# A change to a kernel

A Trainium2 kernel in Tile. Each change is traced through the code before it is run; then its result is given, and at the end why.

## The inputs

From the reference program:

~~~python
D_MODEL = 2048
BATCH = 1
SEQ = 256
DEPTH = 2
N_A_LAYERS = DEPTH // 2
N_B_LAYERS = DEPTH - N_A_LAYERS
NORM_EPS = 1e-6
RWKV_HEAD_SIZE = 64
RWKV_HEADS = D_MODEL // RWKV_HEAD_SIZE
DECAY_LORA = 96
AAA_LORA = 96
MV_LORA = 64
GN_EPS = 64e-5
NSA_HEADS = 16
NSA_GROUPS = 4
NSA_REP = NSA_HEADS // NSA_GROUPS
NSA_HEAD_DIM = D_MODEL // NSA_HEADS
NSA_WIDTH = NSA_HEADS * NSA_HEAD_DIM
KV_WIDTH = NSA_GROUPS * NSA_HEAD_DIM
N_BRANCH = 3
CMP_BLOCK = 32
CMP_STRIDE = 16
CMP_HIDDEN = 256
SEL_BLOCK = 64
SEL_TOP_N = 16
WINDOW = 512
Q_BLOCK = 64
ROPE_DIM = NSA_HEAD_DIM // 4
ROPE_THETA = 500000.0
NEG_INF = -1e30
FORCE_BONUS = 1e4
kernel_name = 'hybrid_rwkv7_nsa_yoco'
_drawn_inputs = setup_inputs
def setup_inputs(seed: int = 0) -> dict:
    key = jax.random.key(seed)
    ks = jax.random.split(key, 32)
    D = D_MODEL
    na, nb = N_A_LAYERS, N_B_LAYERS
    nv = max(na - 1, 0)
    nrm = lambda i, shape, s: jax.random.normal(ks[i], shape, jnp.float32) * s
    return {
        'x': nrm(0, (BATCH, SEQ, D), 1.0),
        'a_norm_g': 1.0 + nrm(1, (na, D), 0.02),
        'a_mu': jax.random.uniform(ks[2], (na, 6, D), jnp.float32),
        'a_w_rkvz': nrm(3, (na, 4, D, D), D ** -0.5),
        'a_w0': jax.random.uniform(ks[4], (na, D), jnp.float32, minval=-6.0, maxval=0.0),
        'a_w1': nrm(5, (na, D, DECAY_LORA), D ** -0.5),
        'a_w2': nrm(6, (na, DECAY_LORA, D), 0.1 * DECAY_LORA ** -0.5),
        'a_a0': nrm(7, (na, D), 0.1),
        'a_a1': nrm(8, (na, D, AAA_LORA), D ** -0.5),
        'a_a2': nrm(9, (na, AAA_LORA, D), 0.1 * AAA_LORA ** -0.5),
        'a_v0': nrm(10, (nv, D), 0.1),
        'a_v1': nrm(11, (nv, D, MV_LORA), D ** -0.5),
        'a_v2': nrm(12, (nv, MV_LORA, D), 0.1 * MV_LORA ** -0.5),
        'a_k_k': 0.85 + nrm(13, (na, D), 0.02),
        'a_k_a': 1.0 + nrm(14, (na, D), 0.02),
        'a_r_k': nrm(15, (na, RWKV_HEADS, RWKV_HEAD_SIZE), 0.1),
        'a_ln_g': 1.0 + nrm(16, (na, D), 0.02),
        'a_ln_b': nrm(17, (na, D), 0.02),
        'a_w_o': nrm(18, (na, D, D), D ** -0.5),
        'kv_norm_g': 1.0 + nrm(19, (D,), 0.02),
        'kv_w': nrm(20, (D, 6 * KV_WIDTH), D ** -0.5),
        'cmp_pe': nrm(21, (2, CMP_BLOCK, NSA_HEAD_DIM), 0.1),
        'cmp_w1': nrm(22, (2, CMP_BLOCK * NSA_HEAD_DIM, CMP_HIDDEN), (CMP_BLOCK * NSA_HEAD_DIM) ** -0.5),
        'cmp_w2': nrm(23, (2, CMP_HIDDEN, NSA_HEAD_DIM), CMP_HIDDEN ** -0.5),
        'b_norm_g': 1.0 + nrm(24, (nb, D), 0.02),
        'b_w_in': nrm(25, (nb, D, 2 * NSA_WIDTH + N_BRANCH * NSA_HEADS), D ** -0.5),
        'b_gate_b': nrm(26, (nb, N_BRANCH * NSA_HEADS), 0.1),
        'b_w_o': nrm(27, (nb, NSA_WIDTH, D), NSA_WIDTH ** -0.5),
        'final_g': 1.0 + nrm(28, (D,), 0.02),
    }
def setup_inputs(seed=0):
    import zlib
    import numpy as np
    out = dict(_drawn_inputs(seed))
    spreads = {}
    factors = {'a_norm_g': 2.949,
     'a_w1': 8.0,
     'a_w2': 8.0,
     'a_a0': 2.905,
     'a_a1': 3.117,
     'a_a2': 3.094,
     'a_k_k': 8.0,
     'a_k_a': 5.961,
     'a_ln_g': 6.762,
     'a_ln_b': 6.572,
     'kv_norm_g': 8.0,
     'cmp_pe': 3.892,
     'b_norm_g': 8.0,
     'b_gate_b': 8.0,
     'final_g': 2.738}
    for name, (base, spread) in spreads.items():
        noise = np.random.default_rng([zlib.crc32(name.encode()), seed]).standard_normal(out[name].shape)
        drawn = base * np.exp(spread * noise) if base else spread * noise
        out[name] = jnp.asarray(drawn.astype(out[name].dtype))
    for name, factor in factors.items():
        out[name] = (out[name] * factor).astype(out[name].dtype)
    return out
~~~

## The kernel

This version passes the check below. Parts that the changes do not touch are left out, as marked.

~~~python
import math
from contextlib import ExitStack
import numpy as np
import concourse.bass as bass
import concourse.tile as tile
from concourse import mybir
from concourse._compat import with_exitstack
F32 = mybir.dt.float32
F32R = mybir.dt.float32r
AF = mybir.ActivationFunctionType
OP = mybir.AluOpType
AX = mybir.AxisListType
PSUM = bass.MemoryType.PSUM
T, D, NK = 256, 2048, 16
LORA = 96
CH = 64
NCH = T // CH
DECAY = math.exp(-0.5)
NEG = -1e30
NCMP = 15
# ... lines 21 to 23 left out
SCALE = 128 ** -0.5
def _layout():
    p = np.arange(128)
    q = np.arange(64)
    f = {}
    f["ident"] = np.eye(128)
    f["bo"] = (p[:, None] // 64 == np.arange(2)[None])
    f["mi"] = (p % 64)[:, None] <= q[None]
    f["mst"] = (p % 64)[:, None] < q[None]
    f["rst"] = np.tile((np.arange(T) % CH != 0)[None], (128, 1))
    half_d = 16
    inv = (np.float32(500000.0) ** (-np.arange(half_d, dtype=np.float32) / np.float32(half_d))).astype(np.float32)
    pos = (np.arange(2)[None] * 128 + p[:, None]).astype(np.float32)
    ang = (pos[:, :, None] * inv[None, None]).astype(np.float32)
    f["cos"] = np.cos(ang.astype(np.float64)).reshape(128, 32)
    f["sin"] = np.sin(ang.astype(np.float64)).reshape(128, 32)
    angc = ((16.0 * (p % NCMP) + 31.0).astype(np.float32)[:, None] * inv[None]).astype(np.float32)
    f["ccos"] = np.cos(angc.astype(np.float64))
    f["csin"] = np.sin(angc.astype(np.float64))
    f["caus"] = np.where(p[None] <= p[:, None], 0.0, NEG)
    tt = np.arange(2)[None] * 128 + p[:, None]
    cend = 16 * np.arange(NCMP) + 31
    vis = cend[None, None] <= tt[:, :, None]
    f["vis"] = np.where(vis | ~vis.any(-1, keepdims=True), 0.0, NEG).reshape(128, 2 * NCMP)
    f["anyv"] = vis.any(-1)
    f["vm"] = [[(r // 64 == i) and (r % 64 // 16 in rows) for i in range(2) for rows in ((0, 2), (1,))] for r in range(128)]
    cols, parts, off = {}, [], 0
    for k, v in f.items():
        v = np.asarray(v, np.float32)
        cols[k] = (off, v.shape[1])
        parts.append(v)
        off += v.shape[1]
    return cols, np.ascontiguousarray(np.concatenate(parts, 1))
COLS, BLOB = _layout()
RAWB, AHEAD, SPLB = 5, 3, 2
HS, HSK = 300, 4
W1D, CXG = 5, 1
KPO = 3
KLAG = 2
AUX = {2: ("B0",), 3: ("G",), 4: ("B1", "Y"), 7: ("A0",), 9: ("A1",), 10: ("T", "M2"), 11: ("M0", "M1")}
NORM = {1: ("nmr", "02"), 4: ("v", "b", "24"), 5: ("46",), 6: ("68",), 7: ("g",), 8: ("+", "z")}
FILLL = (3, 4, 4, 0, 0, 5, 4, 0, 4, 0, 4, 4)
PROLOGUE = ("R0", "R1", 6, "G", "B0", 4, "I", "Y", "B1", 2, "A0", 2, "A1", "M2", "M0", "M1", "V5", 2)
ZHOOK = 9
PACES, PACE, HOLD = (0.0, 1.8, 0.9, 0.9), [0.0], [False]
FILL = (3, 4, 4, 0, 0, 5, 4, 0, 4, 0, 4, 4)
FILLO, LASTFILL = 4, 36
QZ = (0, 25, 24, 1, 2, 23, 22, 21, 3, 20, 19, 18, 4, 17, 16, 15, 14, 13, 12, 11, 10)
SQG, XPG, W2G = 0, 1, 0
ZB = 8
KS, KD = 3, 3
WARM, PRE, KM, MEN = (11, 5, 4, 4), 4, 4, "vsgp"
QTB, QB, PB, TB, OGB, RPB = 1, 8, 3, 3, 1, 1
OLG, VLG = 1, 0
TAILB = 0
AB = dict(PF=(3,4))
OTG = 0
RPG = 0
THB = 0
APOOL = 3
PRI = dict(chPE=0, chE=100, srPE=0, srE=0, skPE=0, skE=0, stE=0, atPE=1000, atE=0, cpPE=0, w=0, mx=0)
DV, DW, DK, DZ, DT, DL, DRM = 2000.0, 1000.0, 1400.0, 1200.0, 1000.0, 8000.0, 1300.0
class Sched:
    def __init__(self):
        self.t = 0.0
        self.bg = []
    def add(self, gen):
        self.bg.append([gen, self.t, None])
    def pump(self):
        for it in list(self.bg):
            if it[1] > self.t:
                continue
            if it[2] is not None and not it[2]():
                continue
            it[2] = None
            try:
                r = next(it[0])
            except StopIteration:
                self.bg.remove(it)
                continue
            if callable(r):
# ... lines 105 to 125 left out
class Weights:
# ... lines 127 to 134 left out
    def add(self, ap, per, queue=True):
# ... lines 136 to 161 left out
    def low(self, n=99):
        while self.due and n:
            n -= 1
            lv, src, hv, eng = self.due.pop(0)
            eng.tensor_tensor(lv, src, hv.bitcast(F32), op=OP.subtract)
    def ensure(self, n):
        while self.split < min(n, len(self.order)):
# ... lines 169 to 174 left out
            src = self.raw[p][0][:, u * per:(u + 1) * per, :]
# ... lines 176 to 178 left out
            eng = self.nc.gpsimd if self.split in self.on_pool else self.nc.vector
            self.nc.scalar.activation(hv, src, AF.Copy)
            self.due.append((lv, src, hv, eng))
# ... lines 182 to 189 left out
def hybrid_kernel(ctx: ExitStack, tc: tile.TileContext, a: dict, out: bass.AP):
    nc = tc.nc
    V, S, G, PE = nc.vector, nc.scalar, nc.gpsimd, nc.tensor
    sch = Sched()
# ... lines 194 to 207 left out
    dram = ctx.enter_context(tc.tile_pool(name="dram", bufs=1, space=bass.MemoryType.DRAM))
# ... lines 209 to 216 left out
            pool.tile([128, 512 if kind == "bank" else 1024], F32, name=f"{kind}{n}", bufs=1)
# ... lines 218 to 226 left out
    vd = dram.tile([NK, 128, T], F32, name="vd")
    zd = dram.tile([NK, 128, T], F32, name="zd")
    def store_heads(d, nb, tt, t, eng):
        for i in range(2):
            dst = bass.AP(tensor=d.tensor, offset=d.offset + 4 * nb * 128 * T + (2 * tt + i) * CH,
                          ap=[[T, 64], [64 * T, 8], [1, 64]])
            eng.dma_start(dst, t[64 * i:64 * i + 64, :].rearrange("p (n d) -> p n d", d=64))
# ... lines 234 to 237 left out
    def by_rows(w, k0, nk, c0, cols):
        return w[k0 * 128:(k0 + nk) * 128, c0:c0 + cols].rearrange("(k p) c -> p k c", p=128)
    def rows(w, c0, cols, queue=True):
        return [u for k in range(0, NK, 2) for u in W.add(by_rows(w, k, 2, c0, cols), 1, queue)]
    def cols128(w, c0):
        for q in range(2):
            W.add(by_rows(w, 8 * q, 8, c0, 128), 4)
# ... lines 245 to 262 left out
    OSEQ = (("L", 0, 10), ("L", 10, 12), ("R", 0, 12), (1, 0, 12), ("L", 12, 14), ("R", 12, 14), (1, 12, 14), (2, 0, 14),
            ("L", 14, 16), ("R", 14, 16), (1, 14, 16), (2, 14, 16))
    ow = {nb: rows(a["a_w_o"][0], 512 * nb, 512, False) for nb in range(1, 4)}
    for n, side in enumerate("LR"):
        ow[side] = [u for k in range(0, NK, 4) for u in W.add(by_rows(a["a_w_o"][0], k, 4, 256 * n, 256), 2, False)]
    for nb, k0, k1 in OSEQ + ((3, 0, 16),):
        W.queue(ow[nb][k0 // 2:k1 // 2] if nb in ("L", "R") else ow[nb][k0:k1])
# ... lines 270 to 272 left out
    for j in range(2):
        rows(kvw, 512 * j, 512)
        w1 = [u for q in range(8) for u in W.add(by_rows(a["cmp_w1"][j], 4 * q, 4, 0, HID), 2, False)]
        for k, u in enumerate(rows(kvw, 1024 + 1024 * j, 512, False)):
# ... lines 277 to 279 left out
    for ph in QZ:
        if ph < 10:
            c0 = 128 * QB0[ph]
            rows(win, c0, 128 * QB0[ph - 1] - c0 if ph else 2096 - c0)
# ... lines 284 to 307 left out
    def load_x(tt, c0, c1):
        nc.sync.dma_start(xt[:, tt, c0:c1], a["x"][0, tt * 128:(tt + 1) * 128, c0:c1])
# ... lines 310 to 319 left out
    ident = C("ident")
# ... lines 321 to 340 left out
    def square(tt, c0, c1, i, eng):
        sl = xt[:, tt, c0:c1]
        if eng is S:
            S.activation(sq[:, :c1 - c0], sl, AF.Square, accum_out=ss[:, tt, i:i + 1])
        else:
            V.scalar_tensor_tensor(sqv[:, :c1 - c0], sl, 1.0, sl, op0=OP.mult, op1=OP.mult, accum_out=ss[:, tt, i:i + 1])
    def rstd0(tt):
        V.tensor_reduce(rs[:, tt, 0:1], ss[:, tt, :], axis=AX.X, op=OP.add)
# ... lines 349 to 368 left out
    def split_into(src, nm, k):
        h, l = ring(nm, k)
        S.activation(h, src, AF.Copy)
        V.tensor_tensor(l, src, h.bitcast(F32), op=OP.subtract)
# ... lines 373 to 380 left out
    def turn_x(kp):
        px = accp("tp")
        for tt in range(2):
            for i in range(2):
                PE.transpose(px[:, i * 256 + tt * 128:i * 256 + tt * 128 + 128],
                             xt[:, tt, (2 * kp + i) * 128:(2 * kp + i + 1) * 128], ident)
        return px
    warm = accp("warm")[:, :128]
    pp = accp("pp")
    def keep_warm(n, src=None):
        for _ in range(n):
            PE.matmul(warm, ones, ones if src is None else src, start=True, stop=True)
    def turn_half(px, tt, kp):
        for i in range(2):
            PE.transpose(px[kp][:, i * 256 + tt * 128:i * 256 + tt * 128 + 128],
                         xt[:, tt, (2 * kp + i) * 128:(2 * kp + i + 1) * 128], ident)
    def scale(tt, c0, c1):
        sl = xt[:, tt, c0:c1]
        V.tensor_scalar(sl, sl, rs[:, tt, 1:2], None, op0=OP.mult)
    def scale_s(tt, c0, c1):
        sl = xt[:, tt, c0:c1]
        S.activation(sl, sl, AF.Copy, scale=rs[:, tt, 1:2])
    def norm_x(k, px, eng):
        S.activation(xn[:, k, 1:], px, AF.Copy, scale=G_A[:, k:k + 1])
        eng.tensor_tensor(xx[:, k, :], xn[:, k, 0:T], xn[:, k, 1:], op=OP.subtract)
    startup = ExitStack()
    startup.enter_context(tc.manual_schedule(engines={dict(v=V, s=S, g=G, p=PE)[c].engine for c in MEN}))
    if True:
# ... lines 409 to 413 left out
        PE.transpose(pp[:, 0:128], prow[:, 0, :], ident)
# ... lines 415 to 422 left out
        scale(0, 0, 256)
# ... lines 424 to 432 left out
        def norm_half(tt):
            S.activation(xn[:, 0, 1 + 128 * tt:129 + 128 * tt], turned_x[0][:, 128 * tt:128 * tt + 128], AF.Copy, scale=G_A[:, 0:1])
# ... lines 435 to 448 left out
        scale(1, 0, 256)
# ... lines 450 to 466 left out
    def prep(kp):
        if kp == 2:
            banks(tp=(6,))
        px = turned_x[kp] if kp < 2 else turn_x(kp)
        for i in range(2) if kp else ():
            k = 2 * kp + i
            sl = px[:, i * 256:i * 256 + 256]
# ... lines 474 to 476 left out
    def prep_params():
        nc.sync.dma_start(cst[:, 128:], a["blob"][:, 128:])
        for n, v in enumerate((a["a_w0"][0], a["a_a0"][0], a["a_k_a"][0],
# ... lines 480 to 482 left out
        PE.transpose(pp[:, 0:128], prow[:, 1, :], ident)
# ... lines 484 to 489 left out
    def mixgen_v():
        yield lambda: "turned" in phase_done
        for k in range(2, NK):
# ... lines 493 to 500 left out
            if k == 3:
                for tt in range(2):
                    scale(tt, 1024, 1536)
# ... lines 504 to 558 left out
    def store_v(nb, ps):
        for tt in range(2):
            t = ph0.tile([128, 512], F32, name="vst", bufs=2)
            S.activation(t, ps[tt], AF.Copy)
            store_heads(vd, nb, tt, t, nc.sync)
    def phase_v():
        ps = [two() for _ in range(3)]
        lo = accp("lora")
        for q in range(4):
# ... lines 568 to 580 left out
            for i, nm in enumerate(("w", "a")):
# ... lines 582 to 593 left out
    def phase_z(nb):
        ps = two()
        yield from rows_block(ps, "z", 512)
        for tt in range(2):
            th = kph.tile([128, 512], F32, name="zth", bufs=2)
            S.activation(th, ps[tt], AF.Tanh, scale=0.5)
            S.activation(th, th, AF.Copy, scale=0.5, bias=0.5)
# ... lines 601 to 605 left out
    late = tc.alloc_tile_pool(name="late", bufs=1, side="right")
    kph = tc.alloc_tile_pool(name="kph", bufs=1)
    SPW = 512 + NCH * (CH + 1) + 256 + 256
# ... lines 609 to 619 left out
    c3 = lambda x: x.rearrange("p (c t) -> p c t", c=NCH)
    def stage_k(j):
        PE, V, S, G = Ranked(nc.tensor, "skPE"), Ranked(nc.vector, "skE"), Ranked(nc.scalar, "skE"), Ranked(nc.gpsimd, "skE")
# ... lines 623 to 626 left out
        BK = sp[:, 0:512].rearrange("p (c x t) -> p c x t", c=NCH, x=2)
        pp = sp[:, 512:512 + NCH * (CH + 1)].rearrange("p (c t) -> p c t", c=NCH)
        kr = sp[:, SPW - 512:SPW - 256]
        at = sp[:, SPW - 256:]
# ... lines 631 to 640 left out
        S.activation(sqk, pk, AF.Square, scale=KK[:, j:j + 1])
# ... lines 642 to 649 left out
        S.activation(thw, la[:, :256], AF.Tanh, scale=0.5, bias=W0H[:, j:j + 1])
        S.activation(tha, la[:, 256:], AF.Tanh, scale=0.5, bias=A0H[:, j:j + 1])
        V.tensor_scalar(sst, rn[:, 256:260].rearrange("p (a b) -> p a b", a=2), 1e-24, None, op0=OP.max)
        G.tensor_tensor(rnt, sst, half[:, 0:4].rearrange("p (a b) -> p a b", a=2), op=OP.pow)
        S.activation(thw, thw, AF.Copy, scale=0.5, bias=0.5)
# ... lines 655 to 660 left out
        for tt in range(2):
            PE.transpose(rn[:, tt * 128:(tt + 1) * 128], rnx[:, tt * 128:(tt + 1) * 128], ident)
        sch.t += 215
        G.memset(pp[:, :, 0:1], 1.0)
        S.activation(pp[:, :, 1:], c3(cum), AF.Exp, scale=-DECAY)
        pinv = tmp("pinv")
        S.activation(pinv, cum, AF.Exp, scale=DECAY)
        an, f = tmp("an"), tmp("f")
        S.activation(an, tha, AF.Copy, scale=-0.5, bias=-0.5)
        S.activation(f, tha, AF.Identity, scale=KAH[:, j:j + 1], bias=KAM[:, j:j + 1])
        V.tensor_tensor(f, ksb, f, op=OP.mult)
# ... lines 672 to 675 left out
        V.tensor_tensor(an, nk, an, op=OP.mult)
        S.activation(kr, f, AF.Copy, scale=RK[:, j:j + 1])
# ... lines 678 to 685 left out
        for c in range(NCH):
# ... lines 687 to 694 left out
        for odd in range(2):
            for q in range(2):
# ... lines 697 to 700 left out
                src = blocks[r0:r0 + 32].rearrange("p n (e s) -> p (n e) s", e=2) if q else blocks[r0:r0 + 32, :, 0:32]
                nc.sync.dma_start(dst, src)
# ... lines 703 to 712 left out
    def stage_t(b):
        PE, V, S, G = Ranked(nc.tensor, "stE"), Ranked(nc.vector, "stE"), Ranked(nc.scalar, "stE"), Ranked(nc.gpsimd, "stE")
        yield lambda: (8 * b + 7) in a1done and (b == 0 or "scan" in phase_done)
# ... lines 716 to 719 left out
        X = late.tile([128, 1024], F32, name="invX", bufs=1)
# ... lines 721 to 735 left out
        def view(t, r0, c0, n, step, rows, colsn, tr=False):
            base = t[:, r0, c0:c0 + 1]
            ap = [list(base.ap[0]), [step * 33, n], [32, rows], [1, colsn]]
            return bass.AP(tensor=base.tensor, offset=base.offset, ap=ap)
        for lv in (2, 4):
# ... lines 741 to 743 left out
            x = X[:, :n * lv * lv].rearrange("p (n i j) -> p n i j", n=n, i=lv)
            sh = [128, n, lv, lv]
            for k in range(lv):
                colA = view(A, lv, k, n, 2 * lv, lv, 1).to_broadcast(sh)
                rowT = view(Tm, k, 0, n, 2 * lv, 1, lv).to_broadcast(sh)
# ... lines 749 to 752 left out
            for k in range(lv):
                colT = view(Tm, lv, lv + k, n, 2 * lv, lv, 1).to_broadcast(sh)
# ... lines 755 to 759 left out
            V.tensor_copy(view(Tm, lv, 0, n, 2 * lv, lv, lv), m2)
        def dot(out, aa, bb, ni, nj, kk):
            x = X[:, :ni * nj * kk].rearrange("p (i j k) -> p i j k", i=ni, j=nj)
            m = 2 if b and ni * nj * kk > 512 else 1
            for i0, i1 in [(ni * n // m, ni * (n + 1) // m) for n in range(m)]:
# ... lines 765 to 772 left out
                V.tensor_reduce(out[:, i0:i1], x[:, i0:i1], axis=AX.X, op=OP.add)
# ... lines 774 to 777 left out
        for lv in (8, 16):
# ... lines 779 to 782 left out
            for g, o in enumerate(corner):
                turn(Tt[:, g * lv:g * lv + lv], Tm[:, o:o + lv, o:o + lv].rearrange("p k j -> p j k"))
            for g, o in enumerate(corner):
# ... lines 786 to 802 left out
    R = [slice(0, 64), slice(64, 128)]
    H = lambda x, h: R[h ^ x]
    NU = NK // 2
    Yb, SPL0 = [], []
    inverse = lambda d, u, q: bass.AP(tensor=d.tensor, offset=d.offset + (q * 64 + u // 2 * 8 + u % 2) * 1024,
                                      ap=[[32, 32], [2048, NCH], [1, 32]])
    slot = lambda c: c % 2 * 2 + c // 2
    def load_a(U, which="AT"):
        sch.require(lambda: "T" not in which or U // 4 in tdone)
        for x in range(2):
            for h in range(2):
                j, at = 2 * U + x, 64 * (h ^ x) + 32
                if "A" in which:
                    d = abdd[j // 8][1]
                    src = bass.AP(tensor=d.tensor, offset=d.offset + (j % 8 * 8 + h) * 2048, ap=[[32, 32], [4096, NCH], [1, 32]])
                    G.dma_start(A10[at:at + 32, x, :, 0:32], src)
                if "T" in which:
                    G.dma_start(T00[64 * h:64 * h + 32, x, :, 0:32], inverse(tnd[U // 4], (j % 8) * 2 + h, 0))
    def load_y(U, eng=G, qs=(1, 0)):
        sch.require(lambda: U // 4 in tdone)
        for q in qs:
            for x in range(2):
                for h in range(2):
                    at = 64 * (h ^ x) + 32 * q
                    eng.dma_start(Yb[U % 2][at:at + 32, x, :, 32 * q:32 * q + 32],
                                inverse(yvd[U // 4], ((2 * U + x) % 8) * 2 + h, q))
    def phase_z3():
        nonlocal A10, T00, vt, zt
        ps = two()
        for k in range(NK):
            yield from rows_step(ps, "z", k, W.get(), 512)
            used.add(("z", k))
            if k == ZHOOK:
                sch.require(lambda: len(a1done) == 16)
                kph.release()
                early = tc.alloc_tile_pool(name="early", bufs=1, side="right", reuse_waits="tile")
                early_pool.append(early)
                one = lambda name, shape: early.tile(shape, F32, name=name)
                SPL0.extend(one(f"spl0{x}", [128, SPW + 256]) for x in range(2))
                A10 = one("a10", [128, 2, NCH, 64])
                Yb.append(one("Yb0", [128, 2, NCH, 64]))
                T00, vt, zt = [one(n, [128, 2, NCH, 64]) for n in ("t00", "vt", "zt")]
                for t in (Yb[0], A10, T00):
                    G.memset(t, 0.0)
        for tt in range(2):
            th = (vt, zt)[tt].rearrange("p x c d -> p (x c d)")
            S.activation(th, ps[tt], AF.Tanh, scale=0.5)
            S.activation(th, th, AF.Copy, scale=0.5, bias=0.5)
            V.tensor_tensor(th, ps[tt], th, op=OP.mult)
            z3.append(th)
    for j in range(16):
        sch.add(stage_k(j))
    for b in range(2):
        sch.add(stage_t(b))
    for nm, i in ZK:
        sch.run((phase_z3() if i == 3 else phase_z(i)) if nm == "z" else phase_k(i))
    phase_done.update(("z", "k"))
    sch.require(lambda: "mixed" in phase_done and len(a1done) == 16)
    ph1.release()
    scan = tc.alloc_tile_pool(name="scan", bufs=1, reuse_waits="tile")
    psum.release()
    psum = open_psum((("bank", 0), ("bank", 1), ("pair", 2), ("pair", 0), ("pair", 1)))
    banks(acc=(0, 1))
    rps = [accp() for _ in range(2)]
# ... lines 867 to 873 stand in the diff
    BKT = [[one(f"bkt{i}{x}", [128, NCH - 1, 2, 64]) for x in range(2)] for i in range(2)]
    mb = one("mb", [128, 2, T])
    ones2 = one("ones2", [128, 2])
    PCH, PBK, OU, GY, GS, AT, XS, STA, SST, NRM = [{} for _ in range(10)]
    mm = dict(stop=True, skip_group_check=True)
    each = [(x, h) for x in range(2) for h in range(2)]
    in_order = ExitStack()
    in_order.enter_context(tc.manual_schedule(engines={e.engine for e in (PE, V, S, G, nc.sync)}))
    SPLIT = (0, 256, 512, 772, 1028, SPW)
    def load_spl(U, pieces=range(10)):
        if len(pieces) == 10:
            for x in range(2):
                nc.sync.dma_start(SPL[U % 2][x][:, :SPW], spd[2 * U + x])
            return
        for i in pieces:
            x, c0, c1 = i // 5, SPLIT[i % 5], SPLIT[i % 5 + 1]
            nc.sync.dma_start(SPL[U % 2][x][:, c0:c1], spd[2 * U + x][:, c0:c1])
# ... lines 891 to 897 stand in the diff
            for i, v in enumerate((a["a_ln_g"][0], a["a_ln_b"][0])):
                src = bass.AP(tensor=v.tensor, offset=v.offset + U * 256 + x * 128 + h * 64, ap=[[0, 64], [256, nu], [1, 64]])
                nc.sync.dma_start(gb[H(x, h), i, x:2 * nu:2], src)
    def load_rows(t, d, U):
        flat = t.rearrange("p x c d -> p x (c d)")
        nc.sync.dma_start(flat[:, 0], d[2 * U])
        for h in range(2):
            nc.sync.dma_start(flat[H(1, h), 1], d[2 * U + 1, R[h]])
    def parts(U, x):
        t = SPL[U % 2][x]
        return (t[:, 0:512].rearrange("p (c x t) -> p c x t", c=NCH, x=2),
                t[:, 512:512 + NCH * (CH + 1)].rearrange("p (c t) -> p c t", c=NCH),
                t[:, SPW - 512:SPW - 256],
                t[:, SPW - 256:].rearrange("p (x c t) -> p x c t", x=2, c=NCH))
    def scale_r(U, x):
        if x == 0:
            PCH[U] = scan.tile([128, 2, NCH], F32, name="pc", bufs=3)
        BK, pp, kr, ar = parts(U, x)
        pr = rps[x][:, 0:256]
        V.tensor_tensor(ar[:, 1], c3(pr), pp[:, :, 1:], op=OP.mult)
        V.tensor_tensor(mb[:, x], pr, kr, op=OP.mult)
        G.tensor_copy(PCH[U][:, x], pp[:, :, CH])
        G.tensor_tensor(ARS[U % 2][x], ar[:, :, 1:, :],
                        pp[:, None, 0:NCH - 1, CH:CH + 1].to_broadcast([128, 2, NCH - 1, CH]), op=OP.mult)
    def prep(step, U):
        if step == "G":
            GY[U] = pair_tile(2).rearrange("p (x c) -> p x c", x=2)
            gp = GY[U][:, :, 0:128].rearrange("p x (c t) -> p x c t", c=NCH)
            for c in range(NCH):
                for x, h in each:
                    PE.matmul(gp[R[h], x, c, :], A10[H(x, h), x, c, :], Yb[U % 2][H(x, h), x, c, 32:64], start=True, **mm)
            gs = scan.tile([128, 2, NCH, 32], F32, name="gs", bufs=1)
            S.activation(gs, gp, AF.Copy)
            GS[U] = gs
            sch.t += 550
        elif step == "Y":
            yp = GY[U][:, :, 128:256].rearrange("p x (c t) -> p x c t", c=NCH)
            for c in range(NCH):
                for x, h in each:
                    PE.matmul(yp[H(x, h), x, c, :], T00[R[h], x, c, :], GS[U][R[h], x, c, :], start=True, **mm)
            for h in range(2):
                lo = slice(64 * h, 64 * h + 32)
                S.activation(Yb[U % 2][lo, :, :, 32:64], yp[lo], AF.Copy)
            sch.t += 550
        elif step[0] == "B":
            x = int(step[1])
            BK = parts(U, x)[0]
            bt = rps[0] if U else PBK[1][:, 512 * x:512 * x + 512]
            for c in range(NCH - 1):
                PE.transpose(bt[:, c * 128:c * 128 + 128], BK[:, c].rearrange("p x t -> p (x t)"), ident)
            S.activation(BKT[U % 2][x], bt[:, :384].rearrange("p (c h k) -> p c h k", c=NCH - 1, h=2), AF.Copy)
            sch.t += 300
        elif step[0] == "A":
            x = int(step[1])
            if x == 0:
                AT[U] = (pair_tile(2), rps[1])
            both, m = AT[U]
            BK, pp, kr, ar = parts(U, x)
            for c in range(NCH):
                o = x * 256 + c * 64
                for e in range(2):
                    for h in range(2):
                        k = h ^ e
                        PE.matmul(both[R[k], h * 512 + o:h * 512 + o + 64], BK[R[h], c, k, :], ar[R[h], 1, c, :], start=True, **mm)
                for h in range(2):
                    PE.matmul(m[R[h], o:o + 64], BK[R[h], c, h, :], ar[R[h], 0, c, :], start=True, **mm)
            sch.t += 900
        else:
            both, m = AT[U]
            i = int(step[1])
# ... lines 968 to 995 stand in the diff
        elif p == 1:
# ... lines 997 to 1010 stand in the diff
                else:
                    V.tensor_tensor(nxt, SST[U][1], pS, op=OP.add)
                dec = None
                if c < NCH - 2:
                    dec = scan.tile([128, 2, 64], F32, name="sP", bufs=2)
                    for x in range(2):
                        S.activation(dec[:, x], nxt[:, x], AF.Copy, scale=PCH[U][:, x, c:c + 1])
                SST[U] = (nxt, dec)
            sch.t += 700
    def stats(U, c):
        if c == 0:
# ... lines 1022 to 1028 stand in the diff
            rg = scan.tile([128, 2, 4], F32, name="rg", bufs=2)
            NRM[U] = (rg, scan.tile([128, 2, 4], F32, name="nmr", bufs=2), scan.tile([128, 2, 4], F32, name="bon", bufs=2))
            OU[U] = scan.tile([128, 2, NCH, 64], F32, name="O", bufs=1)
            V.tensor_tensor(mv, sta[:, :, :, 1:3], sta[:, :, :, 4:6], op=OP.add)
            V.tensor_tensor(rg, sta[:, :, :, 1], sta[:, :, :, 4], op=OP.subtract)
            V.scalar_tensor_tensor(rg, rg, 16.0, rg, op0=OP.mult, op1=OP.mult)
# ... lines 1035 to 1041 stand in the diff
        wide = lambda i: gb[:, i, 2 * (U % 6) + xs.start:2 * (U % 6) + xs.stop, None, :].to_broadcast([128, xs.stop - xs.start, NCH, 64])
        if step == "nmr":
            V.scalar_tensor_tensor(nmr, mv[:, :, :, 0], -0.5, rg, op0=OP.mult, op1=OP.mult)
        elif step == "v":
            (V if U == NU - 1 else G).tensor_tensor(vt[:, xs], vt[:, xs], bon[:, xs, :, None].to_broadcast([128, xs.stop - xs.start, NCH, 64]), op=OP.mult)
        elif step == "b":
            (V if U == NU - 1 else G).tensor_tensor(vt[:, xs], vt[:, xs], wide(1), op=OP.add)
        elif step == "g":
            V.tensor_tensor(O[:, xs], O[:, xs], wide(0), op=OP.mult)
        elif step == "+":
            V.tensor_tensor(O[:, xs], O[:, xs], vt[:, xs], op=OP.add)
        elif step == "z":
            V.tensor_tensor(O[:, xs], O[:, xs], zt[:, xs], op=OP.mult)
# ... lines 1055 to 1061 stand in the diff
            for x, h in each:
                r = H(x, h)
                PE.matmul(yt[x][R[h], i * 64:i * 64 + 64], OU[U][r, x, i, :], ident[r, r], start=True, **mm)
        made = [ring("y", 2 * U + x) for x in range(2)]
        for x, (yh, yl) in enumerate(made):
            S.activation(yh, yt[x], AF.Copy)
            mixed[("y", 2 * U + x)] = (yh, yl)
        for x, (yh, yl) in enumerate(made):
            V.tensor_tensor(yl, yt[x], yh.bitcast(F32), op=OP.subtract)
        sch.t += 350
    ops = {}
    def half_step(o, k, wh, wl):
        mh, ml = need(("y", k))
        for tt in range(2):
            ts = slice(tt * 128, tt * 128 + 128)
            oo = o[:, tt * 256:tt * 256 + 256]
            kw = dict(skip_group_check=True)
            PE.matmul(oo, mh[:, ts], wh, start=k == 0 and tt == 0, stop=False, **kw)
            PE.matmul(oo, mh[:, ts], wl, start=False, stop=False, **kw)
            PE.matmul(oo, ml[:, ts], wh, start=False, stop=k == NK - 1, **kw)
            yield 3 * N256
    def o_part(nb, k0, k1):
        if nb not in ops:
            if nb in (1, 2):
                both = pair_tile(4 - 2 * nb)
                ops[nb] = [both[:, 512 * x:512 * x + 512] for x in range(2)]
            elif nb == 3:
                ops[nb] = [accp("acc") for _ in range(2)]
            else:
                ops[nb] = accp("acc")
        if nb in ("L", "R"):
            for k in range(k0, k1, 2):
                wh, wl = W.get()
                for i in range(2):
                    yield from half_step(ops[nb], k + i, wh[:, i, :], wl[:, i, :])
            if nb == "R" and 0 not in ops:
                ops[0] = [[ops[s][:, tt * 256:tt * 256 + 256] for s in "LR"] for tt in range(2)]
            return
        for k in range(k0, k1):
            yield from rows_step(ops[nb], "y", k, W.get(), 512)
    def stream():
        for j in range(NK):
            yield from cols_block("r", rps[j % 2][:, 0:256])
# ... lines 1105 to 1119 left out
    load_y(0, G, (1,))
    load_a(0, "A")
    fill(6)
    load_y(0, nc.sync, (0,))
    phase_done.add("scan")
    sch.pump()
    load_a(0, "T")
    load_v(0, G)
    fill(10)
    G.memset(ones2, 1.0)
    G.memset(Yb[1], 0.0)
    load_y(1)
    fill(8)
    load_spl(1)
    fill(8)
    PBK[1] = pair_tile(1)
    for step in PROLOGUE:
        if isinstance(step, int):
            fill(step)
        elif step[0] == "V":
            PACE[0] = 0.0
            for _ in range(int(step[1:])):
                sch.pump()
        elif step[0] == "R":
            scale_r(0, int(step[1]))
        elif step == "I":
            phase_done.add("inv")
            PACE[0] = PACES[0]
        else:
            prep(step, 0)
            if step == "Y":
                load_a(1)
    for U in range(NU):
        PBK[U] = pair_tile(U % 2)
        P = U - 1
        PACE[0] = PACES[min(U + 1, 3)]
        for v in range(12):
            HOLD[0] = U > 0 and v in (0, 1, 2, 11)
            phase(U, v // 3, v % 3)
            if v % 3 == 2:
                stats(U, v // 3)
            sch.pump()
            if v == 10 and U + 2 < NU:
                load_y(U + 2, qs=(1,))
            if v == 11:
                finish(U, "rg")
            if v == 0:
                if U and U + 1 < NU:
                    load_y(U + 1, qs=(0,))
                if U + 1 < NU:
                    load_v(U + 1)
            if U == 0 and v == 2:
                PACE[0] = 0.0
                for _ in range(9):
                    sch.pump()
                PACE[0] = PACES[1]
            if v < 10 and U + 2 < NU:
                load_spl(U + 2, (v,))
            if v == 1 and U + 1 < NU:
                scale_r(U + 1, 0)
            if v == 6 and U + 1 < NU:
                scale_r(U + 1, 1)
            if U:
                for step in NORM.get(v, ()):
                    finish(P, step)
            for step in AUX.get(v, ()):
                if step == "T":
                    if U:
                        turn_y(P)
                elif U + 1 < NU:
                    prep(step, U + 1)
            if v == 3 and U == 0:
                for tt in range(2):
                    store_heads(zd, 3, tt, z3[tt], G)
            if v > 7 and U == 0:
                load_gb(0, 6, each[v - 8:v - 7])
            if v == 10 and U in (2, 3, 4, 5):
                load_gb(6, 2, each[U - 2:U - 1])
            if v == 5 and U + 2 < NU:
                load_a(U + 2, "AT" if U != 2 else "A")
            if v == 8 and U == 2:
                load_a(U + 2, "T")
            if v == 8:
                load_rows(vt, vd, U)
            if v == 9:
                load_rows(zt, zd, U)
            fill(FILLO if U + 1 == NU else FILLL[v] if U + 2 == NU else FILL[v])
            sch.pump()
    U = NU - 1
    fill(6)
    finish(U, "nmr")
    halves = [slice(x, x + 1) for x in range(2)]
    for x in range(2):
        finish(U, ("04", "48")[x])
        for step in "vbg+z":
            if step == "g":
                fill(4)
            finish(U, step, halves[x])
# ... lines 1218 to 1227 left out
    def open_kv():
        nonlocal bp, kvp, xlp, ssh, rsh
        scan.release()
# ... lines 1231 to 1239 left out
    def rstd(ss, rs, tt):
        V.tensor_reduce(rs[:, tt, 0:1], ss[:, tt, :], axis=AX.X, op=OP.add)
        V.tensor_scalar(rs[:, tt, 0:1], rs[:, tt, 0:1], 1.0 / D, 1e-6, op0=OP.mult, op1=OP.add)
        G.tensor_tensor(rs[:, tt, 1:2], rs[:, tt, 0:1], half[:, 0:1], op=OP.pow)
    def residual(nb, ps):
        xl = xlp.tile([128, 2, 512], F32, name="xl", bufs=3)
        nc.sync.dma_start(xl, a["x"][0][:, nb * 512:(nb + 1) * 512].rearrange("(a p) c -> p a c", p=128))
        for tt in range(2):
            pieces = ps[tt] if isinstance(ps[tt], list) else [ps[tt]]
            n = 512 // len(pieces)
            for i, piece in enumerate(pieces):
# ... lines 1251 to 1256 left out
    def turn_h(nb, xl):
        for kp in range(2):
            pt = accp("tp")
            for i in range(2):
                for tt in range(2):
                    PE.transpose(pt[:, i * 256 + tt * 128:i * 256 + tt * 128 + 128],
                                 xl[:, tt, (2 * kp + i) * 128:(2 * kp + i + 1) * 128], ident)
            sch.t += 430
            for i in range(2):
                k = nb * 4 + 2 * kp + i
                src = pt[:, i * 256:i * 256 + 256]
                for nm, gg in (("kv", KVG), ("u", BG)):
# ... lines 1269 to 1273 left out
                    S.activation(h, src, AF.Copy, scale=gg[:, k:k + 1])
                    V.scalar_tensor_tensor(l, src, gg[:, k:k + 1], h.bitcast(F32), op0=OP.mult, op1=OP.subtract)
# ... lines 1276 to 1298 left out
    def rope(t, g, cos, sin, pool, eng, bufs=2):
# ... lines 1300 to 1304 left out
        eng.tensor_tensor(w[0], x1, cb, op=OP.mult)
        eng.tensor_tensor(w[1], x2, sb, op=OP.mult)
        eng.tensor_tensor(w[2], x2, cb, op=OP.mult)
        eng.tensor_tensor(w[3], x1, sb, op=OP.mult)
        eng.tensor_tensor(x1, w[0], w[1], op=OP.subtract)
        eng.tensor_tensor(x2, w[2], w[3], op=OP.add)
# ... lines 1311 to 1316 left out
    PE.transpose(pt0[:, 0:64], perow, ident[:64, :64])
    V.tensor_copy(peT, pt0[:, 0:64])
    cmpx = {}
    def kv_k(which, t):
        rope(t, GRP, C("cos"), C("sin"), kvp, V)
        for gp in range(2):
            pt = accp("tp")
            for i in range(2):
                for tt in range(2):
                    PE.transpose(pt[:, i * 256 + tt * 128:i * 256 + tt * 128 + 128], t[:, tt, 2 * gp + i, :], ident)
            S.activation(KT[:, 2 * gp:2 * gp + 2, :, which * 128:which * 128 + 128],
                         pt.rearrange("p (g s t) -> p g s t", g=2, s=2), AF.Copy)
    def kv_c(j, t):
        CXE = G if CXG else V
        hl = [kvp.tile([128, 16, 2, GRP, NCMP], F32R, name=f"cx{v}", bufs=1) for v in range(2)]
        for gp in range(2):
            pt = accp("tp")
            for i in range(2):
                for tt in range(2):
                    PE.transpose(pt[:, i * 256 + tt * 128:i * 256 + tt * 128 + 128], t[:, tt, 2 * gp + i, :], ident)
            for v in range(2):
                tmp = kvp.tile([128, 16, 2, NCMP], F32, name="cxt", bufs=2)
                src = pt.rearrange("p (g c i) -> p i g c", g=2, i=16)[:, :, :, v:v + NCMP]
                for i in range(2):
                    V.tensor_tensor(tmp[:, :, i, :], src[:, :, i, :],
# ... lines 1342 to 1346 left out
    def phase_kv(n, j=None):
# ... lines 1348 to 1359 left out
        for tt in range(2):
            S.activation(t[:, tt].rearrange("p g d -> p (g d)"), ps[tt], AF.Copy, scale=RS[tt])
# ... lines 1362 to 1367 left out
    def compress(j, o):
        PE, V, S, G = Ranked(nc.tensor, "cpPE"), Ranked(nc.vector, "cpPE"), Ranked(nc.scalar, "cpPE"), Ranked(nc.gpsimd, "cpPE")
# ... lines 1370 to 1372 left out
        for m in range(2):
            PE.transpose(pt[:, m * 128:m * 128 + 120], t[:, m * 128:(m + 1) * 128], ident[:120, :120])
# ... lines 1375 to 1380 left out
        S.activation(th, hs, AF.Tanh, scale=0.5)
        V.tensor_scalar(th, th, 0.5, 0.5, op0=OP.mult, op1=OP.add)
        V.tensor_tensor(hs, hs, th, op=OP.mult)
        yield 0.0
        o2 = accp("tp")
        if j == 0:
# ... lines 1387 to 1394 left out
            PE.transpose(o3[:, :60], kc[:60, 0, 0, :], ident[:60, :60])
# ... lines 1396 to 1418 left out
    at = tc.alloc_tile_pool(name="attn", bufs=1)
# ... lines 1420 to 1427 left out
    for tt in range(2):
        rb = at.tile([128, 128], F32, name="rb", bufs=1)
        V.tensor_copy(rb, RS[tt].to_broadcast([128, 128]))
        PE.transpose(pr[:, tt * 128:(tt + 1) * 128], rb, ident)
# ... lines 1432 to 1436 left out
    def phase_q(n):
# ... lines 1438 to 1444 left out
        for tt in range(2):
            S.activation(t[:, tt], ps[tt][:, :128 * nh].rearrange("p (g d) -> p g d", g=nh), AF.Copy, scale=rsq[:, tt:tt + 1])
            if n == 0:
                gl = at.tile([128, 48], F32, name="gl", bufs=2)
                V.scalar_tensor_tensor(gl, ps[tt][:, 128 * nh:nc_], RS[tt], gbias, op0=OP.mult, op1=OP.add)
                S.activation(gl, gl, AF.Tanh, scale=0.5)
# ... lines 1451 to 1456 left out
        for g in range(nh)[::-1]:
            pt = accp("PT")[:, :T]
            for tt in range(2):
                PE.transpose(pt[:, tt * 128:tt * 128 + 128], t[:, tt, g, :], ident)
# ... lines 1461 to 1465 left out
    def phase_z(h):
# ... lines 1467 to 1480 left out
        V.tensor_tensor(z, z, RST, op=OP.mult)
        S.activation(th, z, AF.Tanh, scale=0.5)
        V.scalar_tensor_tensor(z, th, 1.0, z, op0=OP.add, op1=OP.mult)
# ... lines 1484 to 1493 left out
    def weigh(h):
        PE, V, S, G = Ranked(nc.tensor, "atPE"), Ranked(nc.vector, "atE"), Ranked(nc.scalar, "atE"), Ranked(nc.gpsimd, "atE")
# ... lines 1496 to 1501 left out
        parts = list(enumerate(((qh, kh), (qh, kl), (ql, kh))))
# ... lines 1503 to 1517 left out
        V.tensor_tensor(vA, vA, cb, op=OP.add)
        V.tensor_tensor(vc, vc, C("vis").rearrange("p (x c) -> p x c", x=2), op=OP.add)
        V.tensor_reduce(mx[:, 0, 0:2], vA, axis=AX.X, op=OP.max, negate=True)
        V.tensor_reduce(mx[:, :, 2], vc, axis=AX.X, op=OP.max, negate=True)
        V.tensor_tensor(vD, vD, cb, op=OP.add)
# ... lines 1523 to 1527 left out
        c0 = 64 * (h % 2)
        Pc = pcs[:, :, c0 + 32:c0 + 32 + NCMP].bitcast(F32)
        for x in range(2):
            S.activation(P0[:, x], vA[:, x], AF.Exp, bias=mx[:, 0, x:x + 1], accum_out=sm[:, 0, x:x + 1])
        for t in range(2):
            S.activation(Pc[:, t], vc[:, t], AF.Exp, bias=mx[:, t, 2:3], accum_out=sm[:, t, 2:3])
        for x in range(2):
            S.activation(P1[:, x].rearrange("p (s t) -> p s t", s=2), vB[:, x], AF.Exp,
                         bias=mx[:, 1, x:x + 1], accum_out=sm[:, 1, x:x + 1])
# ... lines 1537 to 1544 left out
        S.activation(pcs[:, :, c0:c0 + 32].rearrange("p t (d c) -> p t d c", d=2)[:, :, :, 0:NCMP],
                     Pc[:, :, None, :].to_broadcast([128, 2, 2, NCMP]), AF.Copy)
        V.tensor_tensor(pcs[:, :, c0 + 32:c0 + 32 + NCMP], Pc, pcs[:, :, c0:c0 + NCMP].bitcast(F32), op=OP.subtract)
        yield 600.0
        return P0, P1, pcs
    def attend(p):
        PE, V, S, G = Ranked(nc.tensor, "atPE"), Ranked(nc.vector, "atE"), Ranked(nc.scalar, "atE"), Ranked(nc.gpsimd, "atE")
# ... lines 1552 to 1558 left out
        def turned(pieces, exact=False):
            pt = accp("PT")
            for i, piece in enumerate(pieces):
                PE.transpose(pt[:, i * 128:(i + 1) * 128], piece, ident)
# ... lines 1563 to 1640 left out
    def accumulate(tt, ps, c0, cols, i):
        hv = h2[:, tt, c0:c0 + cols]
        V.tensor_tensor(hv, ps, hv, op=OP.add)
        scr = fin.tile([128, 512], F32, name="scr", bufs=2)
        S.activation(scr[:, :cols], hv, AF.Square, scale=D ** -0.5, accum_out=ssf[:, tt, i:i + 1])
        (G if i < 4 else V).tensor_tensor(hv if i < 3 else h3[:, tt, c0 - 1536:c0 - 1536 + cols], hv, fg[:, c0:c0 + cols], op=OP.mult)
    def finish(tt):
        V.tensor_reduce(rsh[:, tt, 0:1], ssf[:, tt, :], axis=AX.X, op=OP.add)
        G.tensor_tensor(rsh[:, tt, 1:2], rsh[:, tt, 0:1], half[:, 0:1], op=OP.pow)
        for i, (c0, c1) in enumerate(((0, 256), (256, 512), (512, 1024), (1536, 2048), (1024, 1536))):
            hv = h2[:, tt, c0:c1] if i != 3 else h3[:, tt, :]
            if i in (1, 3):
                S.activation(hv, hv, AF.Copy, scale=RS[tt])
            else:
                V.tensor_scalar(hv, hv, RS[tt], None, op0=OP.mult)
            (nc.scalar if i == 3 else nc.sync).dma_start(out[0, tt * 128:(tt + 1) * 128, c0:c1], hv)
    def phase_bo():
# ... lines 1658 to 1674 left out
        for tt in range(2):
# ... lines 1676 to 1685 left out
            finish(tt)
# ... lines 1687 to 1709 left out
~~~

## The check

Each version is built for the chip and then run in the instruction-level simulator with its race detector on. The run must end, and the outputs must be finite and agree with the reference within bounds. A version can fail by a data race, a semaphore race, a deadlock, NaN or inf, wrong values, a read of memory that it has not written, or a refusal by the build. The simulator fills memory that was never written with NaN and refuses most reads of bytes that still belong to an earlier tile. Tile gives a tile its slot at its first write; tiles of one tag take their slots in the order in which the code first writes them, while other ready work may be reordered; a deadlock over slots is found when the kernel is built. The race detector takes semaphore waits and drains, with what follows from them, as order. Queue order serves between TensorE's matmuls and transposes, except in the row-tile case below; on another engine it does not order a compute instruction's write after an earlier compute instruction's read, whatever the distance. It also counts as data races, when nothing orders them, two engines on one PSUM bank and 32-partition quadrant, reads included; two matmuls from different row tiles of one tiling mode into one bank and quadrant; and two Pool instructions in which different Q7 cores both read or both write the same 16 partitions, the cores being counted from each operand's start partition. A wait on an engine's compute instruction covers its earlier compute instructions. Most reads of SBUF or PSUM bytes last written under another tensor's name are refused, padding included.

## Change 1, to the kernel above

~~~diff
--- before.py
+++ after.py
@@ -867,7 +867,7 @@
     one = lambda name, shape: scan.tile(shape, F32, name=name)
     SPL = [SPL0, [one(f"spl1{x}", [128, SPW + 256]) for x in range(2)]]
     Yb.append(one("Yb1", [128, 2, NCH, 64]))
-    UV = [one(f"uv{i}", [128, 2, NCH, 2, 64]) for i in range(2)]
+    UV = [one(f"uv{i}", [128, 2, 2, NCH, 64]) for i in range(2)]
     AMA = [one(f"ama{i}", [128, 2, NCH, 64]) for i in range(2)]
     AMR = [one(f"amr{i}", [128, 2, 2, NCH, 64]) for i in range(2)]
     ARS = [[one(f"ars{i}{x}", [128, 2, NCH - 1, 64]) for x in range(2)] for i in range(2)]
@@ -891,7 +891,7 @@
     def load_v(U, eng=nc.sync):
         for x in range(2):
             for h in range(2):
-                eng.dma_start(UV[U % 2][R[h], 1 - x, :, h, :], vd[2 * U + x, R[h], :].rearrange("p (c d) -> p c d", c=NCH))
+                eng.dma_start(UV[U % 2][R[h], 1 - x, h], vd[2 * U + x, R[h], :].rearrange("p (c d) -> p c d", c=NCH))
     gb = one("gb", [128, 2, 12, 64])
     def load_gb(U, nu, part):
         for x, h in part:
@@ -968,28 +968,36 @@
             out, src, mask = ((AMR[U % 2][:, i], both[:, 512 * i:512 * i + 512], "mi") if i < 2 else (AMA[U % 2], m, "mst"))
             V.tensor_tensor(out.rearrange("p x c t -> p (x c) t"), src.rearrange("p (n t) -> p n t", t=64),
                             C(mask)[:, None, :].to_broadcast([128, 2 * NCH, 64]), op=OP.mult)
+    def view_o(U, c):
+        return PBK[U][:, 0:512].rearrange("p (x c) -> p x c", x=2)[:, :, 64 * c:64 * c + 64]
     def view(U, c0, n):
-        return PBK[U].rearrange("p (x c) -> p x c", x=2)[:, :, c0:c0 + n]
+        return PBK[U][:, 512:896].rearrange("p (x c) -> p x c", x=2)[:, :, c0:c0 + n]
+    def sums(U):
+        for i in range(NCH):
+            for x, h in each:
+                o = 896 + 8 * x + 2 * i
+                PE.matmul(PBK[U][H(x, h), o:o + 2], mb[R[h], x, 64 * i:64 * i + 64], ones2[R[h]], start=True, **mm)
+        sch.t += 300
     def removal(U, c):
         uv, px = UV[U % 2], view(U, 0, 64)
         for x, h in each:
-            PE.matmul(px[H(x, h), x], AMA[U % 2][R[h], x, c, :], uv[R[h], 1 - x, c, h, :], start=True, **mm)
+            PE.matmul(px[H(x, h), x], AMA[U % 2][R[h], x, c, :], uv[R[h], 1 - x, h, c, :], start=x == 0, **mm)
     def phase(U, c, p):
         uv, px, pu, pS = UV[U % 2], view(U, 0, 64), view(U, 64, 64), view(U, 128, 64)
-        O = view(U, 192 + 64 * c, 64)
+        O = view_o(U, c)
         st = SST[U][0] if c else None
         if p == 0:
+            if c == 0:
+                sums(U)
             removal(U, c)
-            if c == 0:
-                for i in range(NCH):
-                    for x, h in each:
-                        o = x * 512 + 448 + 2 * i
-                        PE.matmul(PBK[U][H(x, h), o:o + 2], mb[R[h], x, 64 * i:64 * i + 64], ones2[R[h]], start=False, **mm)
-            else:
-                for k, o in enumerate((px, O)):
-                    for x, h in each:
-                        PE.matmul(o[H(x, h), x], ARS[U % 2][x][R[h], k, c - 1, :], st[R[h], x, :], start=False, **mm)
+            if c:
+                for x, h in each:
+                    PE.matmul(px[H(x, h), x], ARS[U % 2][x][R[h], 0, c - 1, :], st[R[h], x, :], start=False, **mm)
             X = scan.tile([128, 2, 64], F32, name="X", bufs=2)
+            S.activation(X, px, AF.Copy)
+            if c:
+                for x, h in each:
+                    PE.matmul(O[H(x, h), x], ARS[U % 2][x][R[h], 1, c - 1, :], st[R[h], x, :], start=x == 0, **mm)
             S.activation(X, px, AF.Copy)
             XS[U] = X
             sch.t += 350
@@ -997,14 +1005,14 @@
             for x, h in each:
                 PE.matmul(pu[R[1 - h], 1 - x], Yb[U % 2][H(x, h), x, slot(c), :], XS[U][H(x, h), x, :], start=False, **mm)
             for h in range(2):
-                S.activation(uv[R[1 - h], :, c, h, :], pu[R[1 - h]], AF.Copy)
+                S.activation(uv[R[1 - h], :, h, c, :], pu[R[1 - h]], AF.Copy)
             sch.t += 200
         else:
             for x, h in each:
-                PE.matmul(O[H(x, h), x], AMR[U % 2][:, h, x, c, :], uv[:, 1 - x, c, h, :], start=False, **mm)
+                PE.matmul(O[H(x, h), x], AMR[U % 2][:, h, x, c, :], uv[:, 1 - x, h, c, :], start=c == 0 and x == 0, **mm)
             if c < NCH - 1:
                 for x, h in each:
-                    PE.matmul(pS[R[h], x], BKT[U % 2][x][:, c, h, :], uv[:, 1 - x, c, h, :], start=False, **mm)
+                    PE.matmul(pS[R[h], x], BKT[U % 2][x][:, c, h, :], uv[:, 1 - x, h, c, :], start=False, **mm)
                 nxt = scan.tile([128, 2, 64], F32, name="S", bufs=3)
                 if c == 0:
                     V.tensor_copy(nxt, pS)
@@ -1022,7 +1030,7 @@
             STA[U] = (scan.tile([128, 2, 4, 6], F32, name="sta", bufs=2), scan.tile([128, 2, 4, 2], F32, name="mv", bufs=2))
         sta = STA[U][0]
         for x in range(2):
-            V.bn_stats(sta[:, x, c, :], view(U, 192 + 64 * c, 64)[:, x])
+            V.bn_stats(sta[:, x, c, :], view_o(U, c)[:, x])
     def finish(U, step, xs=slice(0, 2)):
         sta, mv = STA[U]
         if step == "rg":
@@ -1035,7 +1043,7 @@
             V.tensor_tensor(rg, rg, mv[:, :, :, 1], op=OP.add)
             V.tensor_scalar(rg, rg, 1.0 / 64.0, 64e-5, op0=OP.mult, op1=OP.add)
             G.tensor_tensor(rg, rg, half[:, 0:8].rearrange("p (a b) -> p a b", a=2), op=OP.pow)
-            S.activation(NRM[U][2], view(U, 448, 8)[:, :, 0:8:2], AF.Copy)
+            S.activation(NRM[U][2], PBK[U][:, 896:912].rearrange("p (x c) -> p x c", x=2)[:, :, 0:8:2], AF.Copy)
             return
         rg, nmr, bon = NRM[U]
         O = OU[U]
@@ -1055,7 +1063,7 @@
         else:
             for n in range(int(step[0]), int(step[1])):
                 x, i = n // 4, n % 4
-                S.activation(O[:, x, i, :], view(U, 192 + 64 * i, 64)[:, x], AF.Identity, scale=rg[:, x, i:i + 1], bias=nmr[:, x, i:i + 1])
+                S.activation(O[:, x, i, :], view_o(U, i)[:, x], AF.Identity, scale=rg[:, x, i:i + 1], bias=nmr[:, x, i:i + 1])
     def turn_y(U):
         yt = [PBK[U][:, x * 512:x * 512 + 256] for x in range(2)]
         for i in range(NCH):
~~~

### Trace

1. The hunks, in order.
 - UV: shape goes from `[128, 2, NCH, 2, 64]` to `[128, 2, 2, NCH, 64]`. The axes are now partition, x, h, c, d, with the same byte count and name.
 - `load_v`: the destination becomes `UV[U % 2][R[h], 1 - x, h]`.
 - `view_o`: new, O at columns 0:512 of PBK[U]. `view` moves to columns 512:896, 192 per x. `sums` is new, at columns 896 to 911.
 - `removal`: new uv index, and `start=x == 0`.
 - `phase` p 0: sums moves in front of removal, px and O updates are split, and an activation into X appears between them.
 - `phase` p 1 and p 2: uv indices; the O matmul starts with `c == 0 and x == 0`.
 - `stats` and `finish`: reads go through `view_o` and the slice 896:912.

2. UV indices. The load fills rows R[h] at (1-x, h, all c). `removal` reads `uv[R[h], 1 - x, h, c, :]`, the same bytes. p 1 writes `uv[R[1 - h], :, h, c, :]`, and p 2 reads `uv[:, 1 - x, h, c, :]`, which is R[h] from the load and R[1-h] from p 1. For x=0, h=1, c=2: rows 64-127 come from the DMA and rows 0-63 from ScalarE. Every byte has a writer under the new order. The DMA destination is [64, 4, 64] against a source rearranged to [64, 4, 64], so the shapes agree.

3. Columns and banks. A pair tile is [128, 1024] fp32, two banks of 512 columns; call them A (0:512) and B (512:1024).
 - O: 256x + 64c, last column 256+192+63 = 511, all in A.
 - px: 512+192x to +63; pu: +64; pS: +128, last column 512+192+191 = 895, all in B.
 - sums: 896+8x+2i, two wide, last 896+8+6+1 = 911, in B.
 No output crosses a bank and no two regions overlap. The read `[:, 896:912]` split by x with `0:8:2` gets columns 896, 898, 900, 902 and the same plus 8, which are the written ones.

4. has_written bits, bank B. In `sums` every matmul has start=True; each clears the bits of B in its two quadrants, keeps data and overwrites two columns, so sums survive. In removal the order from `each` is (0,0), (0,1), (1,0), (1,1). With `H(x,h) = R[h ^ x]`, (0,0) clears R[0] and (0,1) clears R[1]. Then (1,0) writes R[1] and (1,1) writes R[0], both start=False on clear bits, so they overwrite if they execute in that order. pu and pS then find clear bits in each chunk. At c=3 the same clearing recurs, and the sums data stay readable for `finish(U, "rg")`.

5. Bits, bank A. At c=0, p 2 clears with x=0 for both halves, then x=1 overwrites. At c=1 to 3 the p 0 O matmuls clear at x=0 and overwrite, and p 2 adds with start=False. Earlier O columns keep their data. In values, executed in issue order, this is sound.

6. The extra `S.activation(X, px, AF.Copy)`: X is written twice from the same finished px; the O matmuls between go to bank A while px is in B. Is the later use stale? p 1 reads `XS[U]`, bound to the same tile X, and Tile generates the dependencies on both ScalarE writes. The duplicate only costs time. ScalarE reading PSUM fp32 into SBUF is legal.

7. Now the row tiles. All matmuls with K=64 take their row tile from the operand rows R[h], and their column tile from the output rows. Do two different row tiles meet in one bank and quadrant? Before the change, bank = x. Removal: (0,0) row tile 0 to R[0] of bank 0; (0,1) row tile 1 to R[1] of bank 0; (1,0) row tile 0 to R[1] of bank 1; (1,1) row tile 1 to R[0] of bank 1. Each (bank, half) had exactly one row tile. In p 1 before the change, (1,0) had rows H(1,0)=R[1], output `pu[R[1], 0]` in bank 0, again row tile 1. The placement by x kept them apart.

8. After the change, run `sums(0)` by hand with i=0:
 - (0,0): rows R[0], output R[0], columns 896:898, bank B, row tile 0.
 - (0,1): rows R[1], output R[1], columns 896:898, bank B, row tile 1.
 - (1,0): rows R[0], output H(1,0)=R[1], columns 904:906, bank B, row tile 0.
 - (1,1): rows R[1], output H(1,1)=R[0], columns 904:906, bank B, row tile 1.
 So (0,1) and (1,0), adjacent on TensorE, write quadrants 2 and 3 of bank B from different row tiles of the same 64-row mode; (0,0) and (1,1) do so in quadrants 0 and 1. The columns differ, but the collision is per bank and quadrant.

9. Does anything order them? The Trainium skill's PSUM page says different row tiles cannot access one PSUM bank at the same time and that software must synchronise them; its hardware error was measured for exactly such pairs. Tile gives two TensorE instructions queue order only, which does not serve across row tiles. No ScalarE or VectorE step sits between the four matmuls of one `for x, h in each` trip, so no wait for an earlier one's completion falls between them. `in_order` fixes issue order only. The question ends in an unordered pair.

10. The same pattern recurs. Removal: (0,1) row tile 1 and (1,0) row tile 0, both into R[1] of B; at c ≥ 1 the second also relies on the first's clearing. ARS into px: the same pairs. ARS into O at c ≥ 1: `O[H(x, h), x]` in bank A, the same pairs. p 1: (0,0) rows R[0] to R[1], then (1,0) rows R[1] to R[1], both bank B. The p 2 matmuls use `AMR[U % 2][:, h, ...]` and `BKT[U % 2][x][:, ...]`, all 128 rows, so they have one row tile and add no such pair.

11. Remaining places. `stats` reads O in bank A on VectorE, and `finish` reads it on ScalarE; Tile serialises same-bank pairs of different engines within a tensor. For every U but the last, `turn_y` writes columns 0:256 and 512:768 at v=10 of the next U. The sums read came at v=11 of its own U, and for those U the O reads end with step "68" at v=6. "B0" and "B1" for U=0 use PBK[1], with bank x each and K=128 transposes. Nothing there fails.

12. Weighing. Indices, columns and accumulation bits hold, so wrong values or an unwritten read are not indicated. The operands are legal for the engines, and no printed line gives the build a reason to refuse. The fault on every schedule is the merging of both x halves into one bank, which puts two row tiles into one bank and quadrant with nothing between, first at `sums(0)` in U=0, v=0. The race detector is expected to report a PSUM conflict between two TensorE matmuls there.

Verdict before the run: it fails with a data race (chance of passing: 4 in 100).

### Result

The version failed with a data race.

~~~text
PsumBankConflict: PSUM bank conflict (core 0): PE WRITE(pair0_5093) and the earlier PE WRITE(pair0_5093) both use PSUM bank 5, partitions 64-95, and nothing orders them: the earlier instruction is PE instruction #2147 and engine PE is only synchronized with PE instructions through #2076. PSUM collision: two Tensor Engine matmuls from different row tiles (stationary operands at SBUF partitions 64 and 0, tiling mode 64x64) write the same PSUM bank quadrant (partitions 64-127 and 64-127) without ordering. The PE array runs different row tiles of one tiling mode concurrently; on trn2 this is NRT error 1004 (PSUM_COLLISION) at 4 or more fp32 columns per matmul and silently wrong sums at 1-2 columns.
Prior Instruction I-5095 :  PE Matmult out=[dt.float32@pair0_5093_set+66432:[[1024, 64], [1, 2]]] in=[dt.float32@ones2_4712_set+128:[[2, 64], [1, 2]], dt.float32@mb_4711_set+32768:[[512, 64], [1, 64]]] start_tensor_calc=True stop_tensor_calc=True tile_size=(64, 64) tile_position=(64, 64) 
Current Instruction I-5096 :  PE Matmult out=[dt.float32@pair0_5093_set+66440:[[1024, 64], [1, 2]]] in=[dt.float32@ones2_4712_set:[[2, 64], [1, 2]], dt.float32@mb_4711_set+256:[[512, 64], [1, 64]]] start_tensor_calc=True stop_tensor_calc=True tile_size=(64, 64) tile_position=(0, 64) 
~~~

## Trying a fix

Step 8 found it: I-5095 is its (0,1), row tile 64, and I-5096 its (1,0), row tile 0, in bank 5, partitions 64-127. Step 10 lists others. `H` must stop swapping halves at x=1, with `load_a` and `load_y` placing their rows likewise.

~~~diff
--- before.py
+++ after.py
@@ -802,5 +802,5 @@
     early_pool, z3 = [], []
     R = [slice(0, 64), slice(64, 128)]
-    H = lambda x, h: R[h ^ x]
+    H = lambda x, h: R[h]
     NU = NK // 2
     Yb, SPL0 = [], []
@@ -812,5 +812,5 @@
         for x in range(2):
             for h in range(2):
-                j, at = 2 * U + x, 64 * (h ^ x) + 32
+                j, at = 2 * U + x, 64 * h + 32
                 if "A" in which:
                     d = abdd[j // 8][1]
@@ -824,5 +824,5 @@
             for x in range(2):
                 for h in range(2):
-                    at = 64 * (h ^ x) + 32 * q
+                    at = 64 * h + 32 * q
                     eng.dma_start(Yb[U % 2][at:at + 32, x, :, 32 * q:32 * q + 32],
                                 inverse(yvd[U // 4], ((2 * U + x) % 8) * 2 + h, q))
~~~

Sums, px and O now map row tile h to half h for both x. pu maps it to half 1-h, but waits through X after px, and through uv before the next px. Loads, `gb`, `vt`, `zt` and `turn_y` follow `H`, so values should hold; sizes and both banks stay. The remaining risk is a left-out line that assumes the old halves, or a second fault behind the duplicate X activation. Chance of passing: 85 in 100.

The patched version passed the check.

The run confirms that, with `H` no longer swapping halves, the shared banks are free of conflict and the values hold; the patched version was not run on a chip. The patch cures the fault and keeps the separate bank for O, the working bank and the new UV layout. It gives up only the placement of x = 1 in swapped halves. `px` and `pu` still use different row tiles in one bank and half, ordered through X and uv.

## Why change 1 failed

The deciding rule is on the Trainium skill's PSUM page: different row tiles may not use one bank and quadrant at the same time, and software has to order them; queue order does not serve. Before the change x chose the bank, as in `o = x * 512 + 448 + 2 * i`, so within each of these loops every bank and half had one row tile. A chip would be harmed too: the page measured silently wrong sums at 1-2 columns and error 1004 at 4 or more.

The trace in hindsight. The forecast was right. Steps 7 to 9 decided it, and step 8 named the exact pair. Step 9 holds a false statement: "its hardware error was measured for exactly such pairs". These `sums` pairs are two columns wide, where silently wrong sums were measured; error 1004 was measured at four columns or more, a width that the 64-column matmuls of `removal` and `phase` exceed. Step 7 opens too broadly: not all K=64 matmuls take their operand rows from `R[h]`; those of p 1 take them from `H(x, h)`, as that step's own example shows. The printed report names only the first conflict, so it says nothing about the later pairs of step 10. The patched version ran those loops to the end with the halves of x = 1 exchanged, so its correct values bear out the clearing per bank and half in steps 4 and 5, but not the issue order across row tiles that both steps make a condition.

To carry over. When a change packs PSUM regions of matmuls on row tiles (here K = 64) into fewer banks, list for each bank and quadrant which stationary partitions (row tiles) write it; two row tiles of one tiling mode there need an ordering that TensorE queue order does not give.
